# A change to a kernel

A Trainium2 kernel in Tile for eight cores. Each change is traced through the code before it is run; then its result is given, and at the end why.

## The inputs

From the reference program:

~~~python
D_MODEL = 1024
BATCH = 1
SEQ = 512
DEPTH = 2
GRID_W = 64
CTX_LEN = 256
N_MIXERS = 2
BLOCK = 128
WINDOW = 128
HEAD_DIM = 64
A_HEADS = D_MODEL // HEAD_DIM
A_KV_HEADS = max(1, A_HEADS // 8)
B_HEADS = D_MODEL // (2 * HEAD_DIM)
D_FF = 4 * D_MODEL
N_MOD = 6
ROPE_BASE = 10000.0
LN_EPS = 1e-5
SUBLN_EPS = 1e-5
NEG_INF = -1e30
DEEPNORM_ALPHA = (2 * DEPTH) ** 0.25
DEEPNORM_BETA = (8 * DEPTH) ** -0.25
N_A_LAYERS = (DEPTH + 1) // 2
N_B_LAYERS = DEPTH // 2
kernel_name = 'hybrid_swa_sink_diffattn_dit_block'
_drawn_inputs = setup_float32
def setup_float32(seed: int = 0) -> dict:
    key = jax.random.key(0)
    ks = jax.random.split(key, 32)
    D = D_MODEL
    f32 = jnp.float32
    def nrm(k, shape, fan_in, gain=1.0):
        return jax.random.normal(k, shape, f32) * (gain * fan_in ** -0.5)
    def small(k, shape, s):
        return jax.random.normal(k, shape, f32) * s
    return {
        'x': jax.random.normal(ks[0], (BATCH, SEQ, D), f32),
        'c': jax.random.normal(ks[1], (BATCH, D), f32),
        'ctx': jax.random.normal(ks[2], (BATCH, CTX_LEN, D), f32),
        'c_ctx': jax.random.normal(ks[3], (D,), f32),
        'w_ada': nrm(ks[4], (DEPTH, D, N_MOD * D), D, 0.5),
        'b_ada': small(ks[5], (DEPTH, N_MOD * D), 0.02),
        'ln1_g': 1.0 + small(ks[6], (DEPTH, D), 0.05),
        'ln1_b': small(ks[7], (DEPTH, D), 0.02),
        'ln2_g': 1.0 + small(ks[8], (DEPTH, D), 0.05),
        'ln2_b': small(ks[9], (DEPTH, D), 0.02),
        'a_wq': nrm(ks[10], (N_A_LAYERS, D, A_HEADS * HEAD_DIM), D),
        'a_wk': nrm(ks[11], (N_A_LAYERS, D, A_KV_HEADS * HEAD_DIM), D),
        'a_wv': nrm(ks[12], (N_A_LAYERS, D, A_KV_HEADS * HEAD_DIM), D),
        'a_wo': nrm(ks[13], (N_A_LAYERS, A_HEADS * HEAD_DIM, D), A_HEADS * HEAD_DIM, DEEPNORM_BETA),
        'a_sink': small(ks[14], (N_A_LAYERS, A_HEADS), 1.0),
        'b_wq': nrm(ks[15], (N_B_LAYERS, D, B_HEADS * 2 * HEAD_DIM), D),
        'b_wk': nrm(ks[16], (N_B_LAYERS, D, B_HEADS * 2 * HEAD_DIM), D),
        'b_wv': nrm(ks[17], (N_B_LAYERS, D, B_HEADS * 2 * HEAD_DIM), D),
        'b_wo': nrm(ks[18], (N_B_LAYERS, B_HEADS * 2 * HEAD_DIM, D), B_HEADS * 2 * HEAD_DIM, DEEPNORM_BETA),
        'b_lq1': small(ks[19], (N_B_LAYERS, HEAD_DIM), 0.1),
        'b_lk1': small(ks[20], (N_B_LAYERS, HEAD_DIM), 0.1),
        'b_lq2': small(ks[21], (N_B_LAYERS, HEAD_DIM), 0.1),
        'b_lk2': small(ks[22], (N_B_LAYERS, HEAD_DIM), 0.1),
        'b_subln_g': 1.0 + small(ks[23], (N_B_LAYERS, 2 * HEAD_DIM), 0.05),
        'mlp_w1': nrm(ks[24], (DEPTH, D, D_FF), D),
        'mlp_w2': nrm(ks[25], (DEPTH, D_FF, D), D_FF, DEEPNORM_BETA),
    }
def setup_float32(seed=0):
    import zlib
    import numpy as np
    out = dict(_drawn_inputs(seed))
    spreads = {}
    factors = {'ctx': 2.971,
     'b_ada': 3.228,
     'a_wq': 5.559,
     'a_wk': 5.555,
     'a_sink': 8.0,
     'b_lq1': 8.0,
     'b_lk1': 8.0,
     'b_lq2': 8.0,
     'b_lk2': 8.0,
     'b_subln_g': 8.0}
    for name, (base, spread) in spreads.items():
        noise = np.random.default_rng([zlib.crc32(name.encode()), seed]).standard_normal(out[name].shape)
        drawn = base * np.exp(spread * noise) if base else spread * noise
        out[name] = __import__('jax').numpy.asarray(drawn.astype(out[name].dtype))
    for name, factor in factors.items():
        out[name] = (out[name] * factor).astype(out[name].dtype)
    return out
def setup_inputs():
    return {k: jnp.asarray(v).astype(jnp.bfloat16) for k, v in setup_float32(0).items()}
~~~

## The kernel

This version passes the check below. Parts that the changes do not touch are left out, as marked.

~~~python
import math
import ml_dtypes
import numpy as np
import concourse.bass as bass
from concourse import mybir
from concourse.libnrt import (
    PhysicalAddress,
    get_dma_mask_from_physical,
    logical_to_physical_core_id,
)
BF = mybir.dt.bfloat16
F32 = mybir.dt.float32
ALU = mybir.AluOpType
ACT = mybir.ActivationFunctionType
AX = mybir.AxisListType
PE = mybir.EngineType.PE
DVE = mybir.EngineType.DVE
ACTE = mybir.EngineType.Activation
POOL = mybir.EngineType.Pool
ALL = ("core_a", "core_b", "hbm")
GROUPS = [list(range(8))]
ALPHA = 4.0 ** 0.25
EPS = 1e-5
LAM_INIT = 0.8 - 0.6 * math.exp(-0.3)
KT = 8
TX = 64
TC = 32
T = TX + TC
def input_shard_spec():
    return {
        "c": (None, ALL),
        "c_ctx": (ALL,),
        "w_ada": (None, ALL, None),
        "mlp_w1": (None, None, ("core_b", "hbm")),
        "mlp_w2": (None, ("core_b", "hbm"), None),
    }
# ... lines 37 to 47 left out
        own = slice(64 * r, 64 * r + 64)
# ... lines 49 to 56 left out
def _shared_table():
    out = np.zeros((128, 4, 128), np.float32)
    out[:, 0] = np.eye(128)
    out[:, 1] = 1.0 / 1024.0
    for m in range(128):
        if m % 64 < 32:
            out[m + 32, 2, m] = -1.0
        else:
            out[m - 32, 2, m] = 1.0
        out[(m + 64) % 128, 3, m] = 1.0
    return out.reshape(128, 512).astype(ml_dtypes.bfloat16)
def _sink_table():
    out = np.zeros((16, 268), np.float32)
    p = np.arange(128)
    for h in range(16):
        out[h, 0:128] = (h // 2) % 2 == (p // 64)
        out[h, 128:256] = (h // 2) % 4 == (p // 32)
        out[h, 256 + 4 * (h % 2) + h // 4] = 1.0
        out[h, 264 + 2 * (h % 2) + h // 8] = 1.0
    return out.astype(ml_dtypes.bfloat16)
def kernel(tc, ins, outs):
    nc = tc.nc
    ins = {k: v[tuple(slice(None) for _ in v.shape)] for k, v in ins.items()}
# ... lines 80 to 89 left out
    ):
        phase0 = tc.sbuf_pool(name="p0", bufs=1)
        p0 = phase0.__enter__()
        pid = nc.sync.partition_id()
        def mm_bank():
            return pm.tile([128, 512], F32, name="mm")
        def mm_bank_bf():
            return pm.tile([128, 1024], BF, name="mmb", tag="mm")
        c2 = p0.tile([128, 2], BF, name="c2")
        nc.scalar.dma_start(out=c2[:, 0:1], in_=ins["c"].rearrange("o p -> p o"), allow_slow_non_contiguous=True)
        nc.scalar.dma_start(out=c2[:, 1:2], in_=ins["c_ctx"].unsqueeze(1), allow_slow_non_contiguous=True)
        ada = [wp.tile([128, 6144], BF, name="ada0", tag="w")]
        nc.sync.dma_start(out=ada[0][:, 0:2048], in_=ins["w_ada"][0, :, 0:2048])
        vr = p0.tile([128, 2, 128], BF, name="vr")
        tab = sb.tile([128, 512], BF, name="tab")
        ident, avg, perm, swap = (tab[:, 128 * i : 128 * i + 128] for i in range(4))
        nc.scalar.dma_start(out=tab[:], in_=shared_tab[:, :])
        nc.scalar.dma_start(out=vr[0:96, 0, :], in_=ins["b_ada"].rearrange("l (r p) -> (l r) p", p=128))
        mhalf = sb.tile([128, 1], F32, name="mhalf")
        nc.vector.memset(mhalf[:], -0.5)
        cf = p0.tile([128, 2], F32, name="cf")
        ce = p0.tile([128, 2], F32, name="ce")
        scb = sb.tile([128, 2], BF, name="scb")
# ... lines 113 to 117 left out
        xr = wp.tile([128, 6, 1024], BF, name="xr", tag="w")
# ... lines 119 to 123 left out
        wkv = p0.tile([128, 2, KT, 128], BF, name="wkv")
# ... lines 125 to 128 left out
        def after(ins_, dep):
            tc.add_manual_dep(
                ins_.ins,
                dep.ins.name,
                mybir.DependencyInfo(mybir.DependencyClass.Sync, mybir.DependencyReason.DATA),
                reason="load order",
            )
        def follow(ins_, dep):
            tc.add_manual_dep(
                ins_.ins,
                dep.ins.name,
                mybir.DependencyInfo(mybir.DependencyClass.NoSync, mybir.DependencyReason.DATA),
                reason="issue order",
            )
        def stream(dst, src, gate=None):
            d = nc.sync.dma_start(out=dst, in_=src, allow_slow_non_contiguous=True)
            if len(issued) >= 4:
                after(d, issued[-4])
            if gate is not None:
                after(d, gate)
            issued.append(d)
        def load_w(src, gate=None):
            w = wp.tile([128, KT, 1024], BF, name="w", tag="w")
            v = src.rearrange("(k p) n -> p k n", p=128)
            for k in range(0, KT, 2):
                stream(w[:, k : k + 2, :], v[:, k : k + 2, :], gate)
            return w
        mods = sb.tile([128, 2, 48, 2], F32, name="mods")
        bT = sb.tile([128, 96], F32, name="bT")
        vT = sb.tile([128, 65], F32, name="vT")
        def mod_chunks(parts, defer=False):
# ... lines 160 to 162 left out
            def products(a, b):
                for o in range(a, min(b, len(chunks))):
                    l, ch = chunks[o]
                    nc.tensor.matmul(
                        ps[:, 2 * o : 2 * o + 2],
                        ada[l][:, ch * 128 : ch * 128 + 128],
                        scb[:],
                        start=True,
                        stop=True,
                    )
            def exchange():
                mine = p0.tile([128, n], F32, name=f"mm{n}")
                ev = p0.tile([128, 8, n], F32, name=f"me{n}")
                nc.vector.tensor_copy(mine[:], ps[:, 0:n])
                with tc.collective(replica_groups=GROUPS, shared_outs=[ev[:]], sems=1) as cc:
                    inc = cc.remote_dma_broadcast_einops(ev[:], mine[:], remote_sem=cc.sems[0], repeat="R p f -> S p R f")
                    cc.wait_inc(cc.sems[0], inc, acquire=[ev[:]])
                    trig = cc.last_trigger
                return ev, trig
# ... lines 182 to 205 left out
        def transpose_vecs():
            ps = mm_bank_bf()
            nc.tensor.transpose(ps[:, 0:96], vr[0:96, 0, :], ident[0:96, 0:96])
            nc.vector.tensor_copy(bT[:], ps[:, 0:96])
# ... lines 210 to 212 left out
        ctab = sb.tile([128, 1280], BF, name="ctab")
# ... lines 214 to 217 left out
        ada.append(wp.tile([128, 6144], BF, name="ada1", tag="w"))
# ... lines 219 to 221 left out
        w1 = load_w(ins["mlp_w1"][0])
        def mod(l, m):
            return mods[:, l, m * 8 : m * 8 + 8, :]
        def lnv(i, l):
            return vT[:, 16 * i + 8 * l : 16 * i + 8 * l + 8]
        xT = p0.tile([128, KT, 640], BF, name="xT")
        oT = p0.tile([128, KT, T], BF, name="oTown")
        def transpose_rows(src, dst, n, eng):
            ps = mm_bank_bf()
            v = ps[:, 0 : 8 * n].rearrange("p (k t) -> p k t", k=8)
            for k in range(8):
                nc.tensor.transpose(v[:, k, :], src[:, k * 128 : k * 128 + 128], ident[0:n, 0:n])
            if eng == 0:
                nc.vector.tensor_copy(dst, v)
            else:
                nc.scalar.copy(dst, v)
# ... lines 238 to 242 left out
        A0 = p0.tile([128, 8, 2], F32, name="A0")
# ... lines 244 to 246 left out
        hO = p0.tile([128, KT, T], BF, name="hO")
        def modulate(dst, src, k, j, eng=None):
            (eng or nc.vector).tensor_scalar(
                out=dst, in0=src, scalar1=A0[:, k, j : j + 1], scalar2=sh0[:, k, j : j + 1], op0=ALU.mult, op1=ALU.add
            )
# ... lines 252 to 263 left out
        for j, sl in enumerate((slice(0, TX), slice(TX, T))):
# ... lines 265 to 274 left out
        stab = p0.tile([16, 268], BF, name="stab")
        nc.gpsimd.dma_start(out=stab[:], in_=sink_tab[:, :])
        sinkc = p0.tile([16, 1], BF, name="sinkc")
        nc.gpsimd.dma_start(out=sinkc[:], in_=ins["a_sink"].rearrange("o h -> h o"), allow_slow_non_contiguous=True)
        lqk = p0.tile([128, 4, 64], BF, name="lqk")
        for i, n in enumerate(("b_lq1", "b_lk1", "b_lq2", "b_lk2")):
            nc.gpsimd.dma_start(out=lqk[:, i, :], in_=ins[n][0].partition_broadcast(128))
        cosw, coso = ctab[:, 0:384], ctab[:, 384:448]
        sinw, sino = ctab[:, 448:832], ctab[:, 832:896]
        mask = ctab[:, 896:1280]
        kM = [[p0.tile([128, 640], BF, name=f"kM{hh}{g}") for g in range(2)] for hh in range(2)]
        qM = [p0.tile([128, 8, TX], BF, name=f"qM{hh}") for hh in range(2)]
# ... lines 287 to 294 left out
        kT = p0.tile([128, 640], BF, name="kT")
# ... lines 296 to 299 left out
        vS = p0.tile([128, 5, 128], BF, name="vS")
# ... lines 301 to 313 left out
        kraw = p0.tile([128, 384], BF, name="kraw")
        nc.vector.tensor_copy(kT[:, 0:256], ps_c[:, 0:256])
        nc.vector.tensor_copy(kraw[:], ps_w[:, 0:384])
        ps = mm_bank()
        nc.tensor.matmul(ps[:, 0:384], perm, kraw[:], start=True, stop=True)
        krs = p0.tile([128, 384], BF, name="krs")
# ... lines 320 to 322 left out
        for lo, hi in ((0, 256), (256, 640)):
            ps = mm_bank()
            nc.tensor.matmul(ps[:, 0 : hi - lo], swap, kT[:, lo:hi], start=True, stop=True)
            for hh in range(2):
                hs = slice(64 * hh, 64 * hh + 64)
                nc.vector.tensor_copy(kM[hh][hh][hs, lo:hi], kT[hs, lo:hi])
                nc.scalar.copy(kM[hh][1 - hh][hs, lo:hi], ps[hs, 0 : hi - lo])
        def rope_own(raw, dsts, ncol):
            ps = mm_bank()
            v = ps[:, 0 : 8 * ncol].rearrange("p (i t) -> p i t", i=8)
            nc.tensor.matmul(v, perm, raw, start=True, stop=True)
            rs = wk.tile([128, 8, ncol], BF, name="rs")
            rc = wk.tile([128, 8, ncol], BF, name="rc")
            cb = coso.unsqueeze(1).to_broadcast([128, 8, ncol])
            sbb = sino.unsqueeze(1).to_broadcast([128, 8, ncol])
            nc.vector.tensor_tensor(out=rs[:], in0=v, in1=sbb, op=ALU.mult)
            nc.vector.tensor_tensor(out=rc[:], in0=raw, in1=cb, op=ALU.mult)
            for dst, hs in dsts:
                nc.vector.tensor_tensor(out=dst, in0=rs[hs], in1=rc[hs], op=ALU.add)
        full_p = slice(0, 128)
        qraw = p0.tile([128, 8, TX], BF, name="qraw")
        qc = p0.tile([128, 8, TC], BF, name="qc")
# ... lines 345 to 357 left out
        ps = mm_bank_bf()
        nc.tensor.transpose(ps[:, 0:65], vr[0:65, 1, :], ident[0:65, 0:65])
        nc.vector.tensor_copy(vT[:], ps[:, 0:65])
        sr = p0.tile([16, 12], BF, name="sr")
        nc.vector.tensor_tensor(out=sr[:], in0=stab[:, 256:268], in1=sinkc[:].to_broadcast([16, 12]), op=ALU.mult)
        attT = p0.tile([128, 8, T], BF, name="attT")
        zcol = p0.tile([16, 1], BF, name="zcol")
        nc.gpsimd.memset(zcol[:], -1e30)
        def att_scores(un):
            kind, i, hh = un
            lo = 64 * hh
            S = pS.tile([128, 2, 512], F32, name="S")
# ... lines 370 to 383 left out
            P = wk.tile([128, 2, 322], BF, name="P", bufs=4)
            m = wk.tile([128, 4], F32, name="sm", bufs=6)
# ... lines 386 to 391 left out
        def att_transposes(un, P):
# ... lines 393 to 406 left out
            PT = wk.tile([128, 640], BF, name="PT", bufs=3)
# ... lines 408 to 411 left out
        def att_values(un, PT, m, oS):
            kind, i, hh = un
            g = i // 2 if kind else i
            nt = 5 if kind else 2
            po = mm_bank()
            for j in range(nt):
                nc.tensor.matmul(
                    po[:, 0:64],
                    PT[:, j * 128 : j * 128 + 128],
                    vS[:, j, 64 * g : 64 * g + 64],
                    start=j == 0,
                    stop=j == nt - 1,
                )
            nc.vector.tensor_scalar(
                out=oS[:, 64 * hh : 64 * hh + 64], in0=po[:, 0:64], scalar1=m[:, 3:4], scalar2=None, op0=ALU.mult
            )
            if hh:
                pt = mm_bank_bf()
                nc.tensor.transpose(pt[:, 0:128], oS[:], ident)
                a = 2 if kind else 4
                dst = attT[:, 2 * i : 2 * i + 2, 0:TX] if kind else attT[:, 4 * i : 4 * i + 4, TX:T]
                return nc.scalar.copy(dst, pt[:, 0:128].rearrange("p (a t) -> p a t", a=a))
        units = [(k, i, hh) for k, i in ((0, 0), (0, 1), (1, 0), (1, 1), (1, 2), (1, 3)) for hh in range(2)]
        sc, tr = {}, {}
        oS = None
        sc[0], sc[1] = att_scores(units[0]), att_scores(units[1])
        for n in range(len(units) + 1):
# ... lines 439 to 450 left out
            if n:
                un = units[n - 1]
                if un[2] == 0:
                    oS = wk.tile([128, 128], BF, name="oS", bufs=2)
                att_last = att_values(un, tr.pop(n - 1), sc.pop(n - 1)[1], oS)
        m_finish(m_ev)
        lp = p0.tile([128, 2, 64], F32, name="lp")
        ls = p0.tile([128, 2], F32, name="ls")
        nlam = sb.tile([128, 1], F32, name="nlam")
        for t in range(2):
            nc.gpsimd.tensor_tensor(out=lp[:, t], in0=lqk[:, 2 * t], in1=lqk[:, 2 * t + 1], op=ALU.mult)
        nc.vector.tensor_reduce(out=ls[:], in_=lp[:], axis=AX.X, op=ALU.add)
        nc.scalar.activation(out=ls[:], in_=ls[:], func=ACT.Exp)
        nc.vector.tensor_tensor(out=nlam[:], in0=ls[:, 1:2], in1=ls[:, 0:1], op=ALU.subtract)
        nc.vector.tensor_scalar(out=nlam[:], in0=nlam[:], scalar1=-LAM_INIT, scalar2=None, op0=ALU.add)
        def tri(v2, name):
            t = sb.tile([128, 8, 3], F32, name=name)
            nc.gpsimd.tensor_copy(t[:, :, 0:2], v2[:, :, 0:1].to_broadcast([128, 8, 2]))
            nc.gpsimd.tensor_copy(t[:, :, 2:3], v2[:, :, 1:2])
            return t
        def bc(v3, n3):
            return v3[:, :, 0:n3].unsqueeze(3).to_broadcast([128, 8, n3, 32])
        def ln_affine(name, gl, bl, sc, sh, tn):
            A = sb.tile([128, 8, 2], F32, name=name + "A")
            B = sb.tile([128, 8, 2], F32, name=name + "B")
            nc.gpsimd.tensor_scalar(out=A[:], in0=sc, scalar1=1.0, scalar2=None, op0=ALU.add)
            nc.gpsimd.tensor_tensor(out=B[:], in0=A[:], in1=bl.unsqueeze(2).to_broadcast([128, 8, 2]), op=ALU.mult)
            nc.gpsimd.tensor_tensor(out=B[:], in0=B[:], in1=sh, op=ALU.add)
            nc.gpsimd.tensor_tensor(out=A[:], in0=A[:], in1=gl.unsqueeze(2).to_broadcast([128, 8, 2]), op=ALU.mult)
            A3, B3 = tri(A[:], name + "A3"), tri(B[:], name + "B3")
            fA = sb.tile([128, 8, T], BF, name=name + "fA", tag="fullA", bufs=2)
            fB = sb.tile([128, 8, T], BF, name=name + "fB", tag="fullB", bufs=2)
            for f, v in ((fA, A3), (fB, B3)):
                cp = nc.scalar.copy(
                    f[:, :, 0:tn].rearrange("p m (a u) -> p m a u", u=32), bc(v, tn // 32)
                )
                tc.add_manual_dep(
                    cp.ins,
                    att_last.ins.name,
                    mybir.DependencyInfo(mybir.DependencyClass.NoSync, mybir.DependencyReason.DATA),
                    reason="after the attention",
                )
            return fA, fB
        def res_affine(name, gl, bl):
            A = sb.tile([128, 8, 1], F32, name=name + "A")
            B = sb.tile([128, 8, 1], F32, name=name + "B")
            nc.gpsimd.tensor_scalar(out=A[:, :, 0], in0=gl, scalar1=ALPHA, scalar2=None, op0=ALU.mult)
            nc.gpsimd.tensor_scalar(out=B[:, :, 0], in0=bl, scalar1=ALPHA, scalar2=None, op0=ALU.mult)
            return A, B
        def add_residual(banks, gate3, xa, y, t):
            tmp = wk.tile([128, 8, t], F32, name="artmp")
            per = 8 // len(banks)
            for b in range(len(banks)):
                sl = slice(per * b, per * b + per)
                gated(tmp[:, sl, :], banks, gate3, b, t)
                nc.vector.tensor_tensor(out=y[:, sl, 0, :], in0=tmp[:, sl, :], in1=xa[:, sl, :], op=ALU.add)
                last = nc.scalar.activation(out=y[:, sl, 1, :], in_=y[:, sl, 0, :], func=ACT.Square)
            return last
        def gated(dst, banks, gate3, b, t):
            per = 8 // len(banks)
            nc.vector.tensor_tensor(
                out=dst.rearrange("p m (a u) -> p m a u", u=32),
                in0=banks[b][:, 0 : per * t].rearrange("p (m a u) -> p m a u", m=per, u=32),
                in1=bc(gate3, t // 32)[:, per * b : per * b + per],
                op=ALU.mult,
            )
        def layer_norm(y, t, dst=None, A=None, B=None):
            ps = pS.tile([128, 2, 512], F32, name="S")
            st = ps[:, 0, 0 : 2 * t].rearrange("p (a t) -> p a t", a=2)
            for k in range(KT):
                nc.tensor.matmul(st, avg, y[:, k], start=k == 0, stop=k == KT - 1)
            s = wk.tile([128, 3, t], F32, name="lns")
            rb = wk.tile([128, 2, t], BF, name="lnrb")
            nc.scalar.activation(out=s[:, 0], in_=st[:, 0], func=ACT.Square)
            nc.vector.scalar_tensor_tensor(
                out=s[:, 1], in0=st[:, 1], scalar=EPS, in1=s[:, 0], op0=ALU.add, op1=ALU.subtract
            )
            nc.scalar.activation(out=s[:, 2], in_=s[:, 1], func=ACT.Abs_reciprocal_sqrt)
            nc.vector.tensor_copy(rb[:, 0], s[:, 2])
            nc.vector.tensor_tensor(out=rb[:, 1], in0=st[:, 0], in1=s[:, 2], op=ALU.mult)
            n = wk.tile([128, 8, t], BF, name="lnn")
            steps = [
                (n, y[:, :, 0, :], rb[:, 0].unsqueeze(1), ALU.mult),
                (n, n[:], rb[:, 1].unsqueeze(1), ALU.subtract),
            ]
            if dst is not None:
                steps += [(dst, n[:], A[:, :, 0:t], ALU.mult), (dst, dst, B[:, :, 0:t], ALU.add)]
            for o, a, b, op in steps:
                for hf in range(2):
                    sl = slice(4 * hf, 4 * hf + 4)
                    nc.vector.tensor_tensor(
                        out=o[:, sl, :],
                        in0=a[:, sl, :],
                        in1=b.to_broadcast([128, 4, t]) if b.shape[1] == 1 else b[:, sl, :],
                        op=op,
                    )
            return n
        def affine1(dst, n, A1, B1, t, eng):
            tmp = wk.tile([128, 8, t], BF, name="aft1")
            eng.tensor_tensor(out=tmp[:], in0=n[:], in1=A1[:].to_broadcast([128, 8, t]), op=ALU.mult)
            eng.tensor_tensor(out=dst, in0=tmp[:], in1=B1[:].to_broadcast([128, 8, t]), op=ALU.add)
        def send(cc, dst, src, slot, sem):
            inc = 0
            for arm in tc.SwitchCoreId([POOL], n=128):
                peer = logical_to_physical_core_id(arm.logical ^ slot, arm.node_id_4 & 1, trn_type="TRN2")
                pa = PhysicalAddress.from_phys(peer)
                mask_ = get_dma_mask_from_physical(arm.pa.phys, peer)
                inc = bin(mask_).count("1")
                cc.remote_dma(dst, src, remote_sem=sem, pid=pa.pnc, routing_id=pa.rid, dma_engine_mask=mask_)
            return inc
        def proj(w_of, rhs, t, nb=2):
            banks = []
            per = 8 // nb
            for b in range(nb):
                banks.append(mm_bank())
                for m in range(per):
                    mm = per * b + m
                    for k in range(KT):
                        nc.tensor.matmul(
                            banks[b][:, m * t : (m + 1) * t],
                            w_of[:, k, mm * 128 : mm * 128 + 128],
                            rhs[:, k, :],
                            start=k == 0,
                            stop=k == KT - 1,
                        )
            return banks
        def mlp(l, h2, w1s, w2s, gate3, acc, t, hook=None):
            u = p1.tile([128, 4, 8, t], BF, name=f"u{l}", tag="u")
            snd = p1.tile([128, 3, 8, t], BF, name=f"snd{l}", tag="snd")
            rcv = p1.tile([128, 3, 8, t], BF, name=f"rcv{l}", tag="rcv")
            own = None
            with tc.collective(replica_groups=GROUPS, shared_outs=[h2[:], rcv[:]], sems=7) as cc:
                pinc = cc.remote_sem_update_broadcast(cc.sems[6]).ins.remote_sem_inc()
                incs = [send(cc, h2[:, s], h2[:, 0], s, cc.sems[s - 1]) for s in (1, 2, 3)]
                for s in range(4):
                    if s:
                        cc.wait_inc(cc.sems[s - 1], incs[s - 1], acquire=[h2[:, s]])
                    for f4 in range(2):
                        ps = mm_bank()
                        for f in range(4):
                            ff = f4 * 4 + f
                            for k in range(KT):
                                last = nc.tensor.matmul(
                                    ps[:, f * t : (f + 1) * t],
                                    w1s[:, k, ff * 128 : ff * 128 + 128],
                                    h2[:, s, k, :],
                                    start=k == 0,
                                    stop=k == KT - 1,
                                )
                        r = wk.tile([128, 4 * t], BF, name="relu", bufs=2)
                        nc.scalar.activation(out=r[:], in_=ps[:, 0 : 4 * t], func=ACT.Relu)
                        nc.vector.tensor_tensor(
                            out=u[:, s, f4 * 4 : f4 * 4 + 4, :].rearrange("p f t -> p (f t)"),
                            in0=r[:],
                            in1=r[:],
                            op=ALU.mult,
                        )
                    if s == 1 and hook is not None:
                        hook(last)
                rincs = []
                for s in (1, 2, 3, 0):
                    banks = proj(w2s, u[:, s], t, 2 if s else 4)
                    if s:
                        for b in range(2):
                            gated(snd[:, s - 1, 4 * b : 4 * b + 4], banks, gate3, b, t)
                        rincs.append(send(cc, rcv[:, s - 1], snd[:, s - 1], s, cc.sems[2 + s]))
                    else:
                        own = banks
                for s in (1, 2, 3):
                    cc.wait_inc(cc.sems[2 + s], rincs[s - 1], acquire=[rcv[:, s - 1]])
                cc.wait_inc(cc.sems[6], pinc, acquire=[rcv[:]])
            for s in range(3):
                nc.vector.tensor_tensor(out=acc, in0=acc, in1=rcv[:, s], op=ALU.add)
            return own
        xa = sb.tile([128, 8, T], BF, name="xa0")
        xa_op = nc.gpsimd.tensor_scalar(out=xa[:], in0=oT[:], scalar1=ALPHA, scalar2=None, op0=ALU.mult)
        follow(xa_op, hO_last)
        g1 = tri(mod(0, 2), "g1_0")
        A1, B1 = ln_affine("l0m", lnv(0, 0), lnv(1, 0), mod(0, 4), mod(0, 3), T)
        R1 = res_affine("l0r", lnv(0, 0), lnv(1, 0))
        g2 = tri(mod(0, 5), "g2_0")
        banks = proj(wo0, attT, T, 4)
        y = sb.tile([128, 8, 2, T], BF, name="y0", tag="y", bufs=2)
        add_residual(banks, g1, xa[:], y, T)
        phase0.__exit__(None, None, None)
        phase1 = tc.sbuf_pool(name="p1", bufs=1, reuse_waits="tile")
        p1 = phase1.__enter__()
        h2 = p1.tile([128, 4, 8, T], BF, name="h2_0", tag="h2")
        n = layer_norm(y, T, h2[:, 0], A1, B1)
        xa1 = p1.tile([128, 8, T], BF, name="xa1")
        affine1(xa1[:], n, R1[0], R1[1], T, nc.gpsimd)
        late = {}
        def load_kvq(gate):
            late["wv1"] = load_w(ins["b_wv"][0], gate)
            late["wq1"] = load_w(ins["b_wq"][0])
        own = mlp(0, h2, w1, w2, g2, xa1[:], T, load_kvq)
        wv1, wq1 = late["wv1"], late["wq1"]
        y2 = sb.tile([128, 8, 2, T], BF, name="y2", tag="y", bufs=2)
        gate = add_residual(own, g2, xa1[:], y2, T)
        wo1 = load_w(ins["b_wo"][0], gate)
        A2, B2 = ln_affine("l1i", lnv(2, 0), lnv(3, 0), mod(1, 1), mod(1, 0), T)
        R2 = res_affine("l1r", lnv(2, 0), lnv(3, 0))
        h1 = p1.tile([128, 8, T], BF, name="h1")
        n = layer_norm(y2, T, h1[:], A2, B2)
        xa2 = p1.tile([128, 8, TX], BF, name="xa2")
        nx = p1.tile([128, 8, TX], BF, name="nx")
        nc.gpsimd.tensor_copy(nx[:], n[:, :, 0:TX])
        affine1(xa2[:], nx, R2[0], R2[1], TX, nc.gpsimd)
        def alltoall(dst, src):
            with tc.collective(replica_groups=GROUPS, shared_outs=[dst], sems=1) as cc:
                inc = cc.remote_dma_broadcast_einops(dst, src, remote_sem=cc.sems[0], rearrange="R p S f -> S p R f")
                cc.wait_inc(cc.sems[0], inc, acquire=[dst])
        q1raw = p1.tile([128, 8, TX], BF, name="q1raw")
        q1s = p1.tile([128, 8, TX], BF, name="q1s")
        q1 = p1.tile([128, 8, TX], BF, name="q1")
        banks = proj(wq1, h1[:, :, 0:TX], TX)
# ... lines 667 to 674 left out
        rope_own(q1raw[:], [(q1s[:], full_p)], TX)
        alltoall(q1[:], q1s[:])
        k1raw = p1.tile([128, 8, TX], BF, name="k1raw")
        k1s = p1.tile([128, 8, T], BF, name="k1s")
        k1 = p1.tile([128, 8, T], BF, name="k1")
        banks = proj(wk1, h1, T)
        for b in range(2):
            v = banks[b][:, 0 : 4 * T].rearrange("p (i t) -> p i t", i=4)
            nc.vector.tensor_copy(k1raw[:, 4 * b : 4 * b + 4, :], v[:, :, 0:TX])
            nc.scalar.copy(k1s[:, 4 * b : 4 * b + 4, TX:T], v[:, :, TX:T])
        rope_own(k1raw[:], [(k1s[:, :, 0:TX], full_p)], TX)
        alltoall(k1[:], k1s[:])
        v1s = p1.tile([96, 8, 128], BF, name="v1s")
        v1 = p1.tile([96, 8, 128], BF, name="v1")
# ... lines 689 to 696 left out
        a1s = p1.tile([128, 8, TX], BF, name="a1s")
        a1 = p1.tile([128, 8, TX], BF, name="a1")
        q1f = q1[:].rearrange("p r t -> p (r t)")
        k1f = k1[:].rearrange("p r t -> p (r t)")
        sg = p1.tile([128, 1], F32, name="sg")
        nc.gpsimd.tensor_scalar(out=sg[:], in0=vT[:, 64:65], scalar1=1.0 - LAM_INIT, scalar2=None, op0=ALU.mult)
        def diff_scores(b):
            Ps, sm = [], wk.tile([128, 8], F32, name="sm1", bufs=4)
            for t in range(2):
                lo = 64 * t
                S = pS.tile([128, 2, 512], F32, name="S")
# ... lines 708 to 718 left out
                P = wk.tile([128, 768], BF, name="P1", tag="P", bufs=4)
# ... lines 720 to 730 left out
        def diff_values(b, Ps, sm):
            nc.vector.reciprocal(out=sm[:, 4:6], in_=sm[:, 2:4])
            dg = wk.tile([128, 2, 128], BF, name="dg", bufs=2)
# ... lines 734 to 737 left out
            AT = wk.tile([96, 8, 128], BF, name="AT", tag="PT", bufs=3)
# ... lines 739 to 751 left out
            o2 = wk.tile([128, 128], BF, name="o2", bufs=2)
            o1 = wk.tile([128, 128], F32, name="o1", bufs=2)
            nc.scalar.activation(out=o2[:], in_=po[:, 0:128], func=ACT.Square, accum_out=sm[:, 6:7])
            nc.scalar.copy(o1[:], po[:, 0:128])
            return o1, sm
        def diff_norm(b, o1, sm):
            nc.vector.tensor_scalar(
                out=sm[:, 6:7], in0=sm[:, 6:7], scalar1=1.0 / 128, scalar2=EPS, op0=ALU.mult, op1=ALU.add
            )
            nc.gpsimd.tensor_tensor(out=sm[:, 7:8], in0=sm[:, 6:7], in1=mhalf[:], op=ALU.pow)
            on = wk.tile([128, 128], BF, name="on", bufs=2)
            nc.vector.tensor_scalar(out=on[:], in0=o1[:], scalar1=sm[:, 7:8], scalar2=None, op0=ALU.mult)
            pt = mm_bank_bf()
            nc.tensor.transpose(pt[:, 0:128], on[:], ident)
            nc.vector.tensor_scalar(
                out=a1s[:, 2 * b : 2 * b + 2, :].rearrange("p r t -> p (r t)"),
                in0=pt[:, 0:128],
                scalar1=sg[:],
                scalar2=None,
                op0=ALU.mult,
            )
        sc_, va_ = {}, {}
        if True:
            for b in range(6):
# ... lines 776 to 779 left out
                if b >= 2:
                    diff_norm(b - 2, *va_[b - 2])
        w1b = load_w(ins["mlp_w1"][1], late["first"])
        w2b = load_w(ins["mlp_w2"][1])
        alltoall(a1[:], a1s[:])
        g1 = tri(mod(1, 2), "g1_1")
        A1, B1 = ln_affine("l1m", lnv(0, 1), lnv(1, 1), mod(1, 4), mod(1, 3), TX)
        R1 = res_affine("l1s", lnv(0, 1), lnv(1, 1))
        g2 = tri(mod(1, 5), "g2_1")
        banks = proj(wo1, a1, TX, 4)
        y = sb.tile([128, 8, 2, TX], BF, name="y3", tag="y", bufs=2)
        add_residual(banks, g1, xa2[:], y, TX)
        h2 = p1.tile([128, 4, 8, TX], BF, name="h2_1", tag="h2")
        n = layer_norm(y, TX, h2[:, 0], A1, B1)
        xa3 = p1.tile([128, 8, TX], BF, name="xa3")
        affine1(xa3[:], n, R1[0], R1[1], TX, nc.gpsimd)
        own = mlp(1, h2, w1b, w2b, g2, xa3[:], TX)
        y = sb.tile([128, 8, 2, TX], BF, name="y4", tag="y", bufs=2)
        add_residual(own, g2, xa3[:], y, TX)
        n = layer_norm(y, TX)
        fT = p1.tile([128, 8, TX], BF, name="fT")
        G = p1.tile([128, 8, 1], F32, name="Gf")
        Bf = p1.tile([128, 8, 1], F32, name="Bf")
        nc.gpsimd.tensor_copy(G[:, :, 0], lnv(2, 1))
        nc.gpsimd.tensor_copy(Bf[:, :, 0], lnv(3, 1))
        affine1(fT[:], n, G, Bf, TX, nc.vector)
        pt = mm_bank_bf()
        for k in range(KT):
            nc.tensor.transpose(pt[0:64, k * 128 : k * 128 + 128], fT[:, k, :], ident)
        fr = p1.tile([64, 1024], BF, name="fr")
        nc.vector.tensor_copy(fr[:], pt[0:64, :])
        full = wp.tile([64, 8, 1024], BF, name="full", tag="w")
        with tc.collective(replica_groups=GROUPS, shared_outs=[full[:]], sems=1) as cc:
            inc = cc.remote_dma_broadcast_einops(full[:], fr[:], remote_sem=cc.sems[0], repeat="R p f -> S p R f")
            cc.wait_inc(cc.sems[0], inc, acquire=[full[:]])
        nc.sync.dma_start(out=out[0].rearrange("(r p) d -> p r d", p=64), in_=full[:])
        phase1.__exit__(None, None, None)
~~~

## The check

Each version is built for the chip and then run in the instruction-level simulator with its race detector on. The run must end, and the outputs must be finite and agree with the reference within bounds. A version can fail by a data race, a semaphore race, a deadlock, NaN or inf, wrong values, a read of memory that it has not written, or a refusal by the build. The simulator fills memory that was never written with NaN and refuses most reads of bytes that still belong to an earlier tile. Tile gives a tile its slot at its first write; tiles of one tag take their slots in the order in which the code first writes them, while other ready work may be reordered; a deadlock over slots is found when the kernel is built.

## Change 1, to the kernel above

~~~diff
--- before.py
+++ after.py
@@ -327,14 +327,14 @@
                 hs = slice(64 * hh, 64 * hh + 64)
                 nc.vector.tensor_copy(kM[hh][hh][hs, lo:hi], kT[hs, lo:hi])
                 nc.scalar.copy(kM[hh][1 - hh][hs, lo:hi], ps[hs, 0 : hi - lo])
-        def rope_own(raw, dsts, ncol):
+        def rope_own(raw, dsts, ncol, nh=8):
             ps = mm_bank()
-            v = ps[:, 0 : 8 * ncol].rearrange("p (i t) -> p i t", i=8)
+            v = ps[:, 0 : nh * ncol].rearrange("p (i t) -> p i t", i=nh)
             nc.tensor.matmul(v, perm, raw, start=True, stop=True)
-            rs = wk.tile([128, 8, ncol], BF, name="rs")
-            rc = wk.tile([128, 8, ncol], BF, name="rc")
-            cb = coso.unsqueeze(1).to_broadcast([128, 8, ncol])
-            sbb = sino.unsqueeze(1).to_broadcast([128, 8, ncol])
+            rs = wk.tile([128, nh, ncol], BF, name="rs", tag="rs", bufs=2)
+            rc = wk.tile([128, nh, ncol], BF, name="rc", tag="rc", bufs=2)
+            cb = coso.unsqueeze(1).to_broadcast([128, nh, ncol])
+            sbb = sino.unsqueeze(1).to_broadcast([128, nh, ncol])
             nc.vector.tensor_tensor(out=rs[:], in0=v, in1=sbb, op=ALU.mult)
             nc.vector.tensor_tensor(out=rc[:], in0=raw, in1=cb, op=ALU.mult)
             for dst, hs in dsts:
@@ -454,6 +454,9 @@
                     oS = wk.tile([128, 128], BF, name="oS", bufs=2)
                 att_last = att_values(un, tr.pop(n - 1), sc.pop(n - 1)[1], oS)
         m_finish(m_ev)
+        scr = sb.tile([128, 1], F32, name="scr")
+        def table(func, dep):
+            follow(nc.scalar.activation(out=scr[:], in_=mhalf[:], func=func, scale=-1.0), dep)
         lp = p0.tile([128, 2, 64], F32, name="lp")
         ls = p0.tile([128, 2], F32, name="ls")
         nlam = sb.tile([128, 1], F32, name="nlam")
@@ -470,26 +473,24 @@
             return t
         def bc(v3, n3):
             return v3[:, :, 0:n3].unsqueeze(3).to_broadcast([128, 8, n3, 32])
-        def ln_affine(name, gl, bl, sc, sh, tn):
+        def ln_affine(name, gl, bl, sc, sh, tn, dep):
             A = sb.tile([128, 8, 2], F32, name=name + "A")
             B = sb.tile([128, 8, 2], F32, name=name + "B")
             nc.gpsimd.tensor_scalar(out=A[:], in0=sc, scalar1=1.0, scalar2=None, op0=ALU.add)
             nc.gpsimd.tensor_tensor(out=B[:], in0=A[:], in1=bl.unsqueeze(2).to_broadcast([128, 8, 2]), op=ALU.mult)
             nc.gpsimd.tensor_tensor(out=B[:], in0=B[:], in1=sh, op=ALU.add)
             nc.gpsimd.tensor_tensor(out=A[:], in0=A[:], in1=gl.unsqueeze(2).to_broadcast([128, 8, 2]), op=ALU.mult)
-            A3, B3 = tri(A[:], name + "A3"), tri(B[:], name + "B3")
+            return full_tiles(name, tri(A[:], name + "A3"), tri(B[:], name + "B3"), tn, dep)
+        def full_tiles(name, A3, B3, tn, dep):
             fA = sb.tile([128, 8, T], BF, name=name + "fA", tag="fullA", bufs=2)
             fB = sb.tile([128, 8, T], BF, name=name + "fB", tag="fullB", bufs=2)
             for f, v in ((fA, A3), (fB, B3)):
-                cp = nc.scalar.copy(
-                    f[:, :, 0:tn].rearrange("p m (a u) -> p m a u", u=32), bc(v, tn // 32)
-                )
-                tc.add_manual_dep(
-                    cp.ins,
-                    att_last.ins.name,
-                    mybir.DependencyInfo(mybir.DependencyClass.NoSync, mybir.DependencyReason.DATA),
-                    reason="after the attention",
-                )
+                for hf in range(2):
+                    sl = slice(4 * hf, 4 * hf + 4)
+                    cp = nc.scalar.copy(
+                        f[:, sl, 0:tn].rearrange("p m (a u) -> p m a u", u=32), bc(v, tn // 32)[:, sl]
+                    )
+                    follow(cp, dep)
             return fA, fB
         def res_affine(name, gl, bl):
             A = sb.tile([128, 8, 1], F32, name=name + "A")
@@ -525,7 +526,7 @@
             nc.vector.scalar_tensor_tensor(
                 out=s[:, 1], in0=st[:, 1], scalar=EPS, in1=s[:, 0], op0=ALU.add, op1=ALU.subtract
             )
-            nc.scalar.activation(out=s[:, 2], in_=s[:, 1], func=ACT.Abs_reciprocal_sqrt)
+            late["rstd"] = nc.scalar.activation(out=s[:, 2], in_=s[:, 1], func=ACT.Abs_reciprocal_sqrt)
             nc.vector.tensor_copy(rb[:, 0], s[:, 2])
             nc.vector.tensor_tensor(out=rb[:, 1], in0=st[:, 0], in1=s[:, 2], op=ALU.mult)
             n = wk.tile([128, 8, t], BF, name="lnn")
@@ -574,17 +575,19 @@
                             stop=k == KT - 1,
                         )
             return banks
-        def mlp(l, h2, w1s, w2s, gate3, acc, t, hook=None):
+        def mlp(l, prep, residual, w1s, w2s, gate3, t, hook=None):
+            hr = p1.tile([128, 3, 8, t], BF, name=f"hr{l}", tag="hr")
             u = p1.tile([128, 4, 8, t], BF, name=f"u{l}", tag="u")
             snd = p1.tile([128, 3, 8, t], BF, name=f"snd{l}", tag="snd")
             rcv = p1.tile([128, 3, 8, t], BF, name=f"rcv{l}", tag="rcv")
-            own = None
-            with tc.collective(replica_groups=GROUPS, shared_outs=[h2[:], rcv[:]], sems=7) as cc:
+            with tc.collective(replica_groups=GROUPS, shared_outs=[hr[:], rcv[:]], sems=7) as cc:
+                hm = prep()
+                incs = [send(cc, hr[:, s - 1], hm[:], s, cc.sems[s - 1]) for s in (1, 2, 3)]
                 pinc = cc.remote_sem_update_broadcast(cc.sems[6]).ins.remote_sem_inc()
-                incs = [send(cc, h2[:, s], h2[:, 0], s, cc.sems[s - 1]) for s in (1, 2, 3)]
                 for s in range(4):
+                    h = hr[:, s - 1] if s else hm
                     if s:
-                        cc.wait_inc(cc.sems[s - 1], incs[s - 1], acquire=[h2[:, s]])
+                        cc.wait_inc(cc.sems[s - 1], incs[s - 1], acquire=[h])
                     for f4 in range(2):
                         ps = mm_bank()
                         for f in range(4):
@@ -593,65 +596,74 @@
                                 last = nc.tensor.matmul(
                                     ps[:, f * t : (f + 1) * t],
                                     w1s[:, k, ff * 128 : ff * 128 + 128],
-                                    h2[:, s, k, :],
+                                    h[:, k, :],
                                     start=k == 0,
                                     stop=k == KT - 1,
                                 )
                         r = wk.tile([128, 4 * t], BF, name="relu", bufs=2)
-                        nc.scalar.activation(out=r[:], in_=ps[:, 0 : 4 * t], func=ACT.Relu)
+                        act = nc.scalar.activation(out=r[:], in_=ps[:, 0 : 4 * t], func=ACT.Relu)
                         nc.vector.tensor_tensor(
                             out=u[:, s, f4 * 4 : f4 * 4 + 4, :].rearrange("p f t -> p (f t)"),
                             in0=r[:],
                             in1=r[:],
                             op=ALU.mult,
                         )
+                    if s == 0:
+                        acc = residual()
                     if s == 1 and hook is not None:
-                        hook(last)
+                        hook(last, act)
                 rincs = []
+                def receive(s):
+                    cc.wait_inc(cc.sems[2 + s], rincs[s - 1], acquire=[rcv[:, s - 1]])
+                    nc.vector.tensor_tensor(out=acc[:], in0=acc[:], in1=rcv[:, s - 1], op=ALU.add)
                 for s in (1, 2, 3, 0):
                     banks = proj(w2s, u[:, s], t, 2 if s else 4)
                     if s:
                         for b in range(2):
                             gated(snd[:, s - 1, 4 * b : 4 * b + 4], banks, gate3, b, t)
                         rincs.append(send(cc, rcv[:, s - 1], snd[:, s - 1], s, cc.sems[2 + s]))
-                    else:
-                        own = banks
-                for s in (1, 2, 3):
-                    cc.wait_inc(cc.sems[2 + s], rincs[s - 1], acquire=[rcv[:, s - 1]])
+                        if s > 1:
+                            receive(s - 1)
+                receive(3)
                 cc.wait_inc(cc.sems[6], pinc, acquire=[rcv[:]])
-            for s in range(3):
-                nc.vector.tensor_tensor(out=acc, in0=acc, in1=rcv[:, s], op=ALU.add)
-            return own
+            return banks, acc
         xa = sb.tile([128, 8, T], BF, name="xa0")
         xa_op = nc.gpsimd.tensor_scalar(out=xa[:], in0=oT[:], scalar1=ALPHA, scalar2=None, op0=ALU.mult)
         follow(xa_op, hO_last)
         g1 = tri(mod(0, 2), "g1_0")
-        A1, B1 = ln_affine("l0m", lnv(0, 0), lnv(1, 0), mod(0, 4), mod(0, 3), T)
         R1 = res_affine("l0r", lnv(0, 0), lnv(1, 0))
-        g2 = tri(mod(0, 5), "g2_0")
         banks = proj(wo0, attT, T, 4)
         y = sb.tile([128, 8, 2, T], BF, name="y0", tag="y", bufs=2)
+        table(ACT.Abs_reciprocal_sqrt, att_last)
         add_residual(banks, g1, xa[:], y, T)
+        A1, B1 = ln_affine("l0m", lnv(0, 0), lnv(1, 0), mod(0, 4), mod(0, 3), T, att_last)
+        g2 = tri(mod(0, 5), "g2_0")
         phase0.__exit__(None, None, None)
         phase1 = tc.sbuf_pool(name="p1", bufs=1, reuse_waits="tile")
         p1 = phase1.__enter__()
-        h2 = p1.tile([128, 4, 8, T], BF, name="h2_0", tag="h2")
-        n = layer_norm(y, T, h2[:, 0], A1, B1)
-        xa1 = p1.tile([128, 8, T], BF, name="xa1")
-        affine1(xa1[:], n, R1[0], R1[1], T, nc.gpsimd)
         late = {}
-        def load_kvq(gate):
+        def prep0():
+            late["hm"] = p1.tile([128, 8, T], BF, name="hm_0", tag="hm")
+            late["n"] = layer_norm(y, T, late["hm"], A1, B1)
+            return late["hm"]
+        def residual0():
+            xa1 = p1.tile([128, 8, T], BF, name="xa1")
+            affine1(xa1[:], late["n"], R1[0], R1[1], T, nc.vector)
+            return xa1
+        def hook0(gate, act):
             late["wv1"] = load_w(ins["b_wv"][0], gate)
             late["wq1"] = load_w(ins["b_wq"][0])
-        own = mlp(0, h2, w1, w2, g2, xa1[:], T, load_kvq)
+            late["AB"] = ln_affine("l1i", lnv(2, 0), lnv(3, 0), mod(1, 1), mod(1, 0), T, act)
+        own, acc = mlp(0, prep0, residual0, w1, w2, g2, T, hook0)
         wv1, wq1 = late["wv1"], late["wq1"]
+        A2, B2 = late["AB"]
         y2 = sb.tile([128, 8, 2, T], BF, name="y2", tag="y", bufs=2)
-        gate = add_residual(own, g2, xa1[:], y2, T)
+        gate = add_residual(own, g2, acc[:], y2, T)
         wo1 = load_w(ins["b_wo"][0], gate)
-        A2, B2 = ln_affine("l1i", lnv(2, 0), lnv(3, 0), mod(1, 1), mod(1, 0), T)
         R2 = res_affine("l1r", lnv(2, 0), lnv(3, 0))
         h1 = p1.tile([128, 8, T], BF, name="h1")
-        n = layer_norm(y2, T, h1[:], A2, B2)
+        n = layer_norm(y2, T, h1, A2, B2)
+        table(ACT.Exp, late["rstd"])
         xa2 = p1.tile([128, 8, TX], BF, name="xa2")
         nx = p1.tile([128, 8, TX], BF, name="nx")
         nc.gpsimd.tensor_copy(nx[:], n[:, :, 0:TX])
@@ -672,7 +684,8 @@
                 scalar2=None,
                 op0=ALU.mult,
             )
-        rope_own(q1raw[:], [(q1s[:], full_p)], TX)
+            hs = slice(4 * b, 4 * b + 4)
+            rope_own(q1raw[:, hs, :], [(q1s[:, hs, :], full_p)], TX, 4)
         alltoall(q1[:], q1s[:])
         k1raw = p1.tile([128, 8, TX], BF, name="k1raw")
         k1s = p1.tile([128, 8, T], BF, name="k1s")
@@ -682,7 +695,8 @@
             v = banks[b][:, 0 : 4 * T].rearrange("p (i t) -> p i t", i=4)
             nc.vector.tensor_copy(k1raw[:, 4 * b : 4 * b + 4, :], v[:, :, 0:TX])
             nc.scalar.copy(k1s[:, 4 * b : 4 * b + 4, TX:T], v[:, :, TX:T])
-        rope_own(k1raw[:], [(k1s[:, :, 0:TX], full_p)], TX)
+            hs = slice(4 * b, 4 * b + 4)
+            rope_own(k1raw[:, hs, :], [(k1s[:, hs, 0:TX], full_p)], TX, 4)
         alltoall(k1[:], k1s[:])
         v1s = p1.tile([96, 8, 128], BF, name="v1s")
         v1 = p1.tile([96, 8, 128], BF, name="v1")
@@ -752,7 +766,7 @@
             o2 = wk.tile([128, 128], BF, name="o2", bufs=2)
             o1 = wk.tile([128, 128], F32, name="o1", bufs=2)
             nc.scalar.activation(out=o2[:], in_=po[:, 0:128], func=ACT.Square, accum_out=sm[:, 6:7])
-            nc.scalar.copy(o1[:], po[:, 0:128])
+            late["o1"] = nc.scalar.copy(o1[:], po[:, 0:128])
             return o1, sm
         def diff_norm(b, o1, sm):
             nc.vector.tensor_scalar(
@@ -782,35 +796,64 @@
         w1b = load_w(ins["mlp_w1"][1], late["first"])
         w2b = load_w(ins["mlp_w2"][1])
         alltoall(a1[:], a1s[:])
+        table(ACT.Abs_reciprocal_sqrt, late["o1"])
         g1 = tri(mod(1, 2), "g1_1")
-        A1, B1 = ln_affine("l1m", lnv(0, 1), lnv(1, 1), mod(1, 4), mod(1, 3), TX)
         R1 = res_affine("l1s", lnv(0, 1), lnv(1, 1))
         g2 = tri(mod(1, 5), "g2_1")
+        A1, B1 = ln_affine("l1m", lnv(0, 1), lnv(1, 1), mod(1, 4), mod(1, 3), TX, late["o1"])
         banks = proj(wo1, a1, TX, 4)
         y = sb.tile([128, 8, 2, TX], BF, name="y3", tag="y", bufs=2)
         add_residual(banks, g1, xa2[:], y, TX)
-        h2 = p1.tile([128, 4, 8, TX], BF, name="h2_1", tag="h2")
-        n = layer_norm(y, TX, h2[:, 0], A1, B1)
-        xa3 = p1.tile([128, 8, TX], BF, name="xa3")
-        affine1(xa3[:], n, R1[0], R1[1], TX, nc.gpsimd)
-        own = mlp(1, h2, w1b, w2b, g2, xa3[:], TX)
+        def prep1():
+            late["hm"] = p1.tile([128, 8, TX], BF, name="hm_1", tag="hm")
+            late["n"] = layer_norm(y, TX, late["hm"], A1, B1)
+            return late["hm"]
+        def residual1():
+            xa3 = p1.tile([128, 8, TX], BF, name="xa3")
+            affine1(xa3[:], late["n"], R1[0], R1[1], TX, nc.vector)
+            return xa3
+        full = wp.tile([64, 8, 1024], BF, name="full", tag="w")
+        def hook1(gate, act):
+            for r in range(0, 8, 2):
+                nc.vector.memset(full[:, r : r + 2, :], 0.0)
+            GB = sb.tile([128, 2, 8, 3], F32, name="GB")
+            for i in range(2):
+                nc.gpsimd.tensor_copy(GB[:, i], lnv(2 + i, 1).unsqueeze(2).to_broadcast([128, 8, 3]))
+            late["AB"] = full_tiles("fin", GB[:, 0], GB[:, 1], TX, act)
+        own, acc = mlp(1, prep1, residual1, w1b, w2b, g2, TX, hook1)
         y = sb.tile([128, 8, 2, TX], BF, name="y4", tag="y", bufs=2)
-        add_residual(own, g2, xa3[:], y, TX)
-        n = layer_norm(y, TX)
+        add_residual(own, g2, acc[:], y, TX)
         fT = p1.tile([128, 8, TX], BF, name="fT")
-        G = p1.tile([128, 8, 1], F32, name="Gf")
-        Bf = p1.tile([128, 8, 1], F32, name="Bf")
-        nc.gpsimd.tensor_copy(G[:, :, 0], lnv(2, 1))
-        nc.gpsimd.tensor_copy(Bf[:, :, 0], lnv(3, 1))
-        affine1(fT[:], n, G, Bf, TX, nc.vector)
-        pt = mm_bank_bf()
-        for k in range(KT):
-            nc.tensor.transpose(pt[0:64, k * 128 : k * 128 + 128], fT[:, k, :], ident)
         fr = p1.tile([64, 1024], BF, name="fr")
-        nc.vector.tensor_copy(fr[:], pt[0:64, :])
-        full = wp.tile([64, 8, 1024], BF, name="full", tag="w")
-        with tc.collective(replica_groups=GROUPS, shared_outs=[full[:]], sems=1) as cc:
-            inc = cc.remote_dma_broadcast_einops(full[:], fr[:], remote_sem=cc.sems[0], repeat="R p f -> S p R f")
-            cc.wait_inc(cc.sems[0], inc, acquire=[full[:]])
-        nc.sync.dma_start(out=out[0].rearrange("(r p) d -> p r d", p=64), in_=full[:])
+        with tc.collective(replica_groups=GROUPS, shared_outs=[full[:]], sems=3) as cc:
+            layer_norm(y, TX, fT, *late["AB"])
+            for hf in range(2):
+                cs = slice(512 * hf, 512 * hf + 512)
+                pt = mm_bank_bf()
+                for k in range(4):
+                    nc.tensor.transpose(pt[0:64, k * 128 : k * 128 + 128], fT[:, 4 * hf + k, :], ident)
+                (nc.scalar.copy if hf else nc.vector.tensor_copy)(fr[:, cs], pt[0:64, 0:512])
+                for arm in tc.SwitchCoreId([POOL], n=128):
+                    r = arm.logical % 8
+                    peer = logical_to_physical_core_id(arm.logical - r, arm.node_id_4 & 1, trn_type="TRN2")
+                    pa = PhysicalAddress.from_phys(peer)
+                    mask_ = get_dma_mask_from_physical(arm.pa.phys, peer)
+                    cc.remote_dma(
+                        full[:, r, cs],
+                        fr[:, cs],
+                        remote_sem=cc.sems[hf],
+                        pid=pa.pnc,
+                        routing_id=pa.rid,
+                        dma_engine_mask=mask_,
+                    )
+            pinc = cc.remote_sem_update_broadcast(cc.sems[2]).ins.remote_sem_inc()
+            for hf in range(2):
+                cs = slice(512 * hf, 512 * hf + 512)
+                for arm in tc.SwitchCoreId([POOL], n=128):
+                    if arm.logical % 8 == 0:
+                        cc.wait_inc(cc.sems[hf], 4 * 16 + 4 * 8, acquire=[full[:, :, cs]])
+                nc.sync.dma_start(
+                    out=out[0].rearrange("(r p) d -> p r d", p=64)[:, :, cs], in_=full[:, :, cs]
+                )
+            cc.wait_inc(cc.sems[2], pinc, acquire=[full[:]])
         phase1.__exit__(None, None, None)
~~~

### Trace

1. Hunks, in order.
 - `rope_own`: gains `nh=8`; tags `rs` and `rc` get `bufs=2`.
 - New `scr` and `table`, with ACT activations that read `mhalf`.
 - `ln_affine` takes `dep`; `full_tiles` writes `fullA`/`fullB` in halves.
 - `layer_norm` stores `late["rstd"]`.
 - `mlp`: `h2` becomes `hm` (own) and `hr` (three received slots). `prep` and `residual` run inside the collective, the `sems[6]` broadcast moves after the sends, and `receive` interleaves with the sends.
 - Layer 0 caller: `prep0`, `residual0`, `hook0`.
 - q and k: `rope_own` is called per bank with `nh=4`.
 - `late["o1"]` is stored in `diff_values`.
 - Layer 1 caller: `prep1`, `residual1`, `hook1` (which zeroes `full` and builds `GB`).
 - Tail: two column halves are sent to one core, with literal wait 96, on `sems[0..2]`.

2. `rope_own`, trip b=0. `q1raw[:, 0:4, :]` is [128,4,64]. `ps[:, 0:256]` viewed as i=4 matches it at N=256, 1 KiB of a 2 KiB bank. `rs` is [128,4,64], the broadcasts are `[128, nh, ncol]`, and `dst = q1s[:, 0:4, :]` matches `rs[full_p]`. Trip b=1 uses slice 4:8. For k, `k1s[:, hs, 0:TX]` is written by DVE and `TX:T` by ACT, which are disjoint columns. The phase 0 call keeps nh=8, so the tag is sized to 1 KiB. Growth is at most one extra slot per tag, 2 KiB in all.

3. Does `rope_own` inside the bank loop run out of `mm` banks? `proj(...)` with nb=2 holds two, and each rope call takes one. `proj(wo0, attT, T, 4)` already holds four at once, so at least four exist: 2 + 1 + 1 fits. Bank 0 is also free once its copies are done.

4. `table`: `in_=mhalf[:]` was written by `nc.vector.memset(mhalf[:], -0.5)`, and scale -1 makes it 0.5. Both Abs_reciprocal_sqrt and Exp of 0.5 are finite. `scr` is written only by ACT and never read. The deps `att_last`, `late["rstd"]`, `late["o1"]` and `act` are all ScalarE instructions traced earlier, so the NoSync edges point backwards on one queue and form no cycle.

5. Is `late` bound when `layer_norm` runs? The first call is inside `prep0`, reached from `mlp(0, ...)`, after `late = {}`. `late["o1"]` is set by `diff_values` before `table(..., late["o1"])`. `late["first"]` is used as before.

6. `full_tiles`: half 0 writes `f[:, 0:4, 0:tn]` from `bc(v, tn // 32)[:, 0:4]`. For T=96 that is [128,4,3,32] on both sides; for TX it is [128,4,2,32]. `GB[:, i]` is [128,8,3], filled by gpsimd from `lnv(2 + i, 1)`, columns 40:48 and 56:64 of `vT`, in SBUF, which is legal for that engine. The readers use `A[:, :, 0:t]`, so columns 64:96 are never read for TX.

7. Rotation of `fullA`, bufs=2: l0m, l1i, l1m, fin. l1i is written in `hook0` while l0m has already been read by `prep0`'s norm. l1m takes l0m's slot. fin is written in `hook1` into l1i's slot, last read by the h1 norm. No write waits on a later reader.

8. `layer_norm` with a tile as `dst`: `(dst, n[:], A...)` and `(dst, dst, B...)` index with `o[:, sl, :]` and `a[:, sl, :]`, both valid on a tile. Only `b` needs `.shape`, and it is an AP. `h1`, `hm` and `fT` are all [128,8,t].

9. `mlp` opening. `hr` and `rcv` are in `shared_outs`; `hm` is only a local source. `send(cc, hr[:, s - 1], hm[:], ...)` has [128,8,t] on both ends. Trip s=0 has `h = hm`; s=1 has `h = hr[:, 0]` after `wait_inc(sems[0])`; s=3 has `hr[:, 2]` after `sems[2]`. The old s index maps to s-1 everywhere. Bytes: old h2 at T is 4·8·96·2 = 6144; the new 4608 + 1536 = 6144.

10. Do closures see the wrong `y`, `A1` or `R1`? `prep0` runs before `y` is rebound to y3, and `prep1` runs with y3, before `y4`. `residual0` and `residual1` run at s=0 with their layer's R1. `late["n"]` is the `lnn` tile of that norm, and no other norm runs before `residual` reads it.

11. `receive`: the second loop goes s=1 send; s=2 send, receive(1); s=3 send, receive(2); s=0 proj; receive(3). `rincs[s - 1]` exists in each case. Can the cores wait in a circle? Every core sends slot 1 and 2 before waiting for slot 1, sends slot 3 before waiting for slot 2, and all three before waiting for slot 3. The partner for slot s is logical ^ s, which is symmetric, so each awaited transfer precedes its wait on its sender. `acc` is assigned at s=0, before any receive. Each DVE add reads `rcv[:, s - 1]` after its own acquire; the last `wait_inc(cc.sems[6], pinc, acquire=[rcv[:]])` follows the reads.

12. Is the moved `sems[6]` broadcast able to starve a wait? It is issued before the first data wait on every core and is still consumed once at the end, so each core posts it without needing another's.

13. `acc` held across `proj(..., 4)`: `own` holds four banks until `add_residual`, and no `mm_bank` lies between. `gated(snd...)` frees its two banks before. This matches the earlier occupancy.

14. `full` is first written in `hook1`, while `w1b` and `w2b` are live. Can the DVE memset wait on a slot that needs later DVE work? At `hook0` the live tiles `w1` and `w2` coexist with queued `wv1` and `wq1`, but the pool's buffer count is in lines left out. Older w tiles (wo1, wq1, wv1) are all finished by mlp(1). A two-slot pool would make the memset wait for `w1b`, and `ada0`, `xr` and `ada1`, with `w1` loading behind them, make that very unlikely.

15. Remote writes into `full` against the local memset: `shared_outs=[full[:]]` opens after `hook1`'s four memsets, which cover r 0..7, all 1024 columns and all 64 partitions. The memsets are earlier accesses of the same tile, so the collective's opening carries that dependency.

16. Tail transposes: hf=0 uses fT chunks 0..3 into `pt[0:64, 0:512]`, then `fr[:, 0:512]`; hf=1 uses chunks 4..7 into the same columns of a new `pt`, then `fr[:, 512:1024]`. Each is bf16, SBUF in, PSUM out. The copies are by DVE and ACT, which can read PSUM. Each `fr` half is written before its send.

17. Receiver: `r = arm.logical % 8`, peer = logical - r, so cores 0..7 all write into core 0's `full[:, r, cs]`. Slots are disjoint by r and columns by hf. Every one of core 0's slots, its own included, gets both halves. Each half has its own semaphore, so increments of hf=1 cannot satisfy the hf=0 wait, the mix-up that the Trainium skill's DMA page describes for transfers in flight sharing one semaphore.

18. Is 96 right? Each sender adds `bin(mask_).count("1")`, a property of the pair. Eight senders, four with 16 and four with 8, give 64 + 32 = 96. The mask function is not printed, so the split cannot be confirmed; a total below 96 would hang core 0, and a larger one would let the read run early. The two factors 4 in `4 * 16 + 4 * 8` sum to eight, as the eight senders require.

19. Cores 1..7: no wait in their arms and no incoming write; `nc.sync.dma_start` reads the memset zeros. These are written and finite, so there is neither a NaN nor an unwritten read. Their own `out` then holds zeros, whereas it held the full result before. Whether the comparison reads those copies is not settled by the printed lines. The explicit zero fill fits a result taken from core 0.

20. Exit: core 0 waits for both halves and stores each after its wait. `wait_inc(cc.sems[2], pinc, acquire=[full[:]])` follows the stores. Every core posts `sems[2]` after issuing its sends and before its waits, so no circle forms.

21. Weighing: shapes, names, rotation and exchange order all close. The riskiest new access is core 0's store of `full[:, :, cs]`, closed by `cc.wait_inc(cc.sems[hf], 4 * 16 + 4 * 8, ...)` if the masks sum to 96. The leftover doubts are that sum and the zero outputs of cores 1..7. The forecast is a pass, with wrong values or a hang as the alternatives.

Verdict before the run: it passes the check (chance of passing: 70 in 100).

### Result

The version passed the check.

## Why change 1 passed

A near version read memory that it had not written, or went out of bounds:

~~~text
concourse.bass_interp.WorkerFailure: Worker process crashed during simulation: 2 (exit code 1), 3 (exit code 1), 6 (exit code 1), 8 (exit code 1)
Worker 2 raised RuntimeError: Attempt to read data for sbuf tensor full_4462 (id: 239) accessed memory that's potentially conflicting with
- w_771 (line 151, id: 83)
(The other workers' errors are in this exception's `raised`, and on stderr.)
~~~

From that version to this one:

~~~diff
--- before.py
+++ after.py
@@ -813,5 +813,8 @@
             affine1(xa3[:], late["n"], R1[0], R1[1], TX, nc.vector)
             return xa3
+        full = wp.tile([64, 8, 1024], BF, name="full", tag="w")
         def hook1(gate, act):
+            for r in range(0, 8, 2):
+                nc.vector.memset(full[:, r : r + 2, :], 0.0)
             GB = sb.tile([128, 2, 8, 3], F32, name="GB")
             for i in range(2):
@@ -821,5 +824,4 @@
         y = sb.tile([128, 8, 2, TX], BF, name="y4", tag="y", bufs=2)
         add_residual(own, g2, acc[:], y, TX)
-        full = wp.tile([64, 8, 1024], BF, name="full", tag="w")
         fT = p1.tile([128, 8, TX], BF, name="fT")
         fr = p1.tile([64, 1024], BF, name="fr")
~~~

The easiest place to break is the final store. `nc.sync.dma_start(...)` reads `full[:, :, cs]` on all eight cores, but every remote write goes to the core with `arm.logical - r`, so the other seven receive nothing in `full`. Their only writer is `nc.vector.memset(full[:, r : r + 2, :], 0.0)` in `hook1`. Its four trips cover all 8 slots, 1024 columns and 64 partitions.

The memset does two things. It gives `full` defined bytes, and as the first write of a tag `w` tile it makes Tile hand over the slot only after the earlier weight tile there is released. The near version lacks it and has `full` created after `add_residual`. Its message says that reading `full_4462` touched memory "potentially conflicting with" `w_771`, a weight tile from `load_w`. The workers named (2, 3, 6, 8) fit cores that only read, though how workers map to cores is not printed. The rule that bytes of an earlier tile may not be read comes from the check and the message.

On core 0, `wait_inc` executes nothing; it makes the later store of that half wait for its count. One semaphore per half and 96 per half let the store follow all eight arrivals. The store stands after the join of the arms, so on every core it is held to the largest count that any arm announces; on cores 1 to 7, whose arms announce nothing, the join makes up the 96, so their store does not hang.

On a chip. No chip run of this version is shown, and a pass in the simulator leaves that open.

The trace in hindsight. The forecast was right. Steps 15 and 19 decided it: the memset covers every slot, and it is what cores 1..7 read.

Step 20 gives the code order rightly, but its reason is false: "Every core posts `sems[2]` after issuing its sends and before its waits, so no circle forms" treats the waits as executed. A default `wait_inc` holds nothing itself; it makes later accesses to the acquired buffers wait. Steps 11 and 12 speak of waits in the same way. In step 11 what waits is the DVE add that reads `rcv[:, s - 1]`, together with the DVE work queued behind it, and the order of sends given there still rules out a circle.

Steps 3, 13 and 14 could not read the pool sizes, which are not printed: steps 3 and 13 argued from the banks that the earlier code already used, step 14 from "very unlikely". The pass shows that no slot deadlock exists. Step 18 left 96 open; the pass settles that core 0 neither hangs nor races at that count in the simulator. Step 19's doubt is settled: zeros on the other cores are accepted.

To carry over. When a gather to all cores becomes a gather to one while every core still reads the buffer, find which local write covers the whole buffer on the cores that receive nothing, and check that it precedes the read.
